# A change to a kernel

A Trainium2 kernel in raw Bass. Each change is traced through the code before it is run; then its result is given, and at the end why.

## The inputs

From the reference program:

~~~python
D_MODEL = 1024
BATCH = 1
SEQ = 2048
DEPTH = 2
CHUNK = 64
D_MIX = D_MODEL
N_GROUPS = 4
GROUP_W = D_MIX // N_GROUPS
HEAD_DIM = 64
N_HEADS_G = GROUP_W // HEAD_DIM
FOX_BLOCK = 128
SWA_WINDOW = 128
SWA_CHUNKS = SWA_WINDOW // CHUNK
SWA_KV_HEADS = 2
KV_W = SWA_KV_HEADS * HEAD_DIM
RWKV_LORA = 64
RWKV_PRE = 3 * GROUP_W + 2 * RWKV_LORA
CONV_WIDTH = 3
ROPE_THETA = 10000.0
EPS = 1e-6
RWKV_LN_EPS = 64e-5
IN_COLS = (GROUP_W, GROUP_W, GROUP_W, N_HEADS_G, GROUP_W,
           RWKV_PRE, GROUP_W,
           GROUP_W, KV_W, KV_W, GROUP_W,
           GROUP_W, GROUP_W, GROUP_W, GROUP_W)
D_IN = 3 * GROUP_W + N_HEADS_G + GROUP_W + RWKV_PRE + GROUP_W + GROUP_W + 2 * KV_W + GROUP_W + 4 * GROUP_W
kernel_name = "hybrid_fox_rwkv7_swa_shortconv_trunk"
_drawn_inputs = setup_inputs
def setup_inputs(seed: int = 0) -> dict:
    key = jax.random.key(seed)
    ks = jax.random.split(key, 24)
    f32 = jnp.float32
    L = DEPTH
    def nrm(k, shape, scale):
        return jax.random.normal(k, shape, f32) * scale
    return {
        "x": nrm(ks[0], (BATCH, SEQ, D_MODEL), 1.0),
        "norm_g": 1.0 + nrm(ks[1], (L, D_MODEL), 0.02),
        "w_in": nrm(ks[2], (L, D_MODEL, D_IN), D_MODEL ** -0.5),
        "fox_b_f": 2.0 + nrm(ks[3], (L, N_HEADS_G), 0.5),
        "fox_q_norm": 1.0 + nrm(ks[4], (L, HEAD_DIM), 0.02),
        "fox_k_norm": 1.0 + nrm(ks[5], (L, HEAD_DIM), 0.02),
        "rwkv_mu": jax.random.uniform(ks[6], (L, RWKV_PRE), f32),
        "rwkv_w0": -3.0 + nrm(ks[7], (L, GROUP_W), 0.5),
        "rwkv_w_up": nrm(ks[8], (L, RWKV_LORA, GROUP_W), 0.1 * RWKV_LORA ** -0.5),
        "rwkv_a0": nrm(ks[9], (L, GROUP_W), 0.1),
        "rwkv_a_up": nrm(ks[10], (L, RWKV_LORA, GROUP_W), 0.5 * RWKV_LORA ** -0.5),
        "rwkv_k_k": 0.85 + nrm(ks[11], (L, GROUP_W), 0.05),
        "rwkv_k_a": 1.0 + nrm(ks[12], (L, GROUP_W), 0.05),
        "rwkv_r_k": nrm(ks[13], (L, N_HEADS_G, HEAD_DIM), 0.1),
        "rwkv_ln_g": 1.0 + nrm(ks[14], (L, GROUP_W), 0.02),
        "rwkv_ln_b": nrm(ks[15], (L, GROUP_W), 0.02),
        "swa_sinks": nrm(ks[16], (L, N_HEADS_G), 0.5),
        "swa_q_norm": 1.0 + nrm(ks[17], (L, HEAD_DIM), 0.02),
        "swa_k_norm": 1.0 + nrm(ks[18], (L, HEAD_DIM), 0.02),
        "conv_w": nrm(ks[19], (L, CONV_WIDTH, GROUP_W), CONV_WIDTH ** -0.5),
        "w_out": nrm(ks[20], (L, D_MIX, D_MODEL), D_MIX ** -0.5),
    }
def setup_inputs(seed=0):
    import zlib
    import numpy as np
    out = dict(_drawn_inputs(seed))
    spreads = {}
    factors = {'fox_q_norm': 8.0,
     'fox_k_norm': 8.0,
     'rwkv_w_up': 8.0,
     'rwkv_a0': 3.029,
     'rwkv_k_k': 4.39,
     'rwkv_ln_g': 7.222,
     'rwkv_ln_b': 6.724,
     'swa_sinks': 8.0,
     'swa_q_norm': 8.0,
     'swa_k_norm': 8.0}
    for name, (base, spread) in spreads.items():
        noise = np.random.default_rng([zlib.crc32(name.encode()), seed]).standard_normal(out[name].shape)
        drawn = base * np.exp(spread * noise) if base else spread * noise
        out[name] = __import__('jax').numpy.asarray(drawn.astype(out[name].dtype))
    for name, factor in factors.items():
        out[name] = (out[name] * factor).astype(out[name].dtype)
    return out
~~~

## The kernel

This version passes the check below. Parts that the changes do not touch are left out, as marked.

~~~python
import concourse.bass as bass
from concourse import mybir
from contextlib import ExitStack
import numpy as np
F32 = mybir.dt.float32
F32R = mybir.dt.float32r
BF16 = mybir.dt.bfloat16
ALU = mybir.AluOpType
ACT = mybir.ActivationFunctionType
AX = mybir.AxisListType
L, T, DM = 2, 2048, 1024
GW, HD, NH = 256, 64, 4
DIN = 3972
KC = DM // 128
TB = 512
NB = T // TB
NT = T // 128
PAD = 64
CH = 64
R_FQ, R_FK, R_FV, R_FF, R_FG = 0, 256, 512, 768, 772
R_PRE, R_RG, R_SQ, R_SK, R_SV, R_SG = 1028, 1924, 2180, 2436, 2564, 2692
# ... lines 22 to 29 left out
class Phase:
# ... lines 31 to 41 left out
    def sem(self, n):
        self.sems.append(self.nc.alloc_semaphore(f"{self.name}_{n}"))
# ... lines 44 to 47 left out
class Projector:
    def __init__(self, P, nc, l, w_in, h_hi, h_lo, projT):
# ... lines 50 to 55 left out
        self.raw_in, self.raw_free, self.whi_rdy = P.sem("raw_in"), P.sem("raw_free"), P.sem("whi_rdy")
# ... lines 57 to 64 left out
    def act_load(self, act, r, m=128):
        act.wait_ge(self.raw_free, 1)
        act.sem_inc(self.raw_free, -1)
        act.dma_start(self.raw[:, :, 0:m], self.wl[:, bass.ds(r, m)].rearrange("(k p) c -> p k c", p=128)).then_inc(self.raw_in, 16)
    def act_split(self, act, q, m=128):
        act.wait_ge(self.raw_in, 16)
        act.sem_inc(self.raw_in, -16)
# ... lines 72 to 112 left out
def phase_project(nc, l, x, w_in, par, consts, projT, h_hi, h_lo):
    with ExitStack() as ctx:
# ... lines 115 to 117 left out
        NX, NG, BT = 4, 3, TB // 128
# ... lines 119 to 132 left out
        def tiles(eng, body):
# ... lines 134 to 139 left out
        def _(sp):
# ... lines 141 to 163 left out
            tiles(sp, body)
# ... lines 165 to 169 left out
        def _(act):
# ... lines 171 to 199 left out
            tiles(act, body)
        @block.gpsimd
        def _(pool):
# ... lines 203 to 210 left out
            tiles(pool, lambda row, q, follows: J.pool_weights(pool, q))
        @block.tensor
        def _(pe):
# ... lines 214 to 236 left out
            tiles(pe, body)
        @block.vector
        def _(v):
# ... lines 240 to 262 left out
            tiles(v, body)
PREP_FILL = (("th", 16), ("lora", 24), ("ssk", 20), ("bs", 36))
SCAN_FILL = (("tok", 7), ("p2", 5), ("s3", 5), ("s4", 4), ("s5", 5), ("s6", 5), ("s7", 6), ("s8", 5), ("s9", 6), ("wz", 6), ("g", 8), ("c0", 10), ("c1", 22), ("y", 2))
assert sum(n for _, n in PREP_FILL) == sum(n for _, n in SCAN_FILL) == 3 * KC * NB
def units_done(plan, stage):
    unit, before = 3 * KC, 0
# ... lines 269 to 272 left out
def phase_rwkv_prep(nc, l, projT, par, lora, consts, rw, pend, w_in, h_hi, h_lo):
    with ExitStack() as ctx:
# ... lines 275 to 289 left out
        names = ("c_in", "half_rdy", "xs_rdy", "v_rdy", "v_st", "th_rdy", "lora_rdy", "t_rdy", "cum_rdy", "exp_rdy", "sqk_rdy", "ssk_rdy", "mx_rdy", "nrm_rdy", "rk_rdy", "bs_rdy", "out_rdy", "out_st", "pend_st")
# ... lines 291 to 303 left out
        def _(sp):
# ... lines 305 to 314 left out
            def body(i, q, row, follows):
                if follows is not None:
                    load(i + 1, 1 - q)
                sp.wait_ge(s["v_rdy"], 1)
                sp.sem_inc(s["v_rdy"], -1)
# ... lines 320 to 337 left out
        def _(v):
# ... lines 339 to 347 left out
            def body(i, q, row, follows):
# ... lines 349 to 359 left out
                ins.then_inc(s["v_rdy"], 1)
# ... lines 361 to 402 left out
        def _(act):
# ... lines 404 to 409 left out
            def body(i, q, row, follows):
# ... lines 411 to 437 left out
                evac("bs")
# ... lines 439 to 446 left out
        def _(pe):
            M = nc.tensor.matmul
            pe.wait_ge(s["c_in"], 64)
            def body(i, q, row, follows):
                tile = J.pe_tile(pe, q)
                def fill(stage):
                    for _ in range(dict(PREP_FILL)[stage]):
# ... lines 454 to 474 left out
                fill("bs")
            units(pe, body)
def phase_rwkv_scan(nc, l, rw, pend, consts, masks, mixT, w_in, projT, h_hi, h_lo):
    with ExitStack() as ctx:
# ... lines 479 to 511 left out
        def tiles(eng, body):
# ... lines 513 to 515 left out
        def _(sp):
# ... lines 517 to 530 left out
            def store(t, row, e):
                for b in range(NB):
                    if b == NB - 1:
                        take(sp, s["y_a"])
                        sp.dma_start(mixT[GW:2 * GW, bass.ds(t * 128, 128)].rearrange("(k p) t -> p k t", p=128), yst[:]).then_inc(s["y_st"], 16)
                    J.sp_store(sp, row, b)
            load(0, 0)
            for t in range(NT):
                if t + 1 < NT:
                    load(t + 1, (t + 1) % 2)
                store(t, R_RG + 128 * t, t % 2)
# ... lines 542 to 545 left out
        def _(pool):
            tiles(pool, lambda t, row, e: J.pool_weights(pool, e))
        @block.tensor
        def _(pe):
# ... lines 550 to 563 left out
            def body(t, row, e):
                tile = J.pe_tile(pe, e)
                def fill(stage):
                    for _ in range(dict(SCAN_FILL)[stage]):
# ... lines 568 to 616 left out
                for c, rdy, done, f in ((0, "s2_d", "s_m", "c0"), (1, "s_d", "s2_m", "c1")):
# ... lines 618 to 627 left out
                    ins.then_inc(s[done], 1)
# ... lines 629 to 634 left out
            tiles(pe, body)
        @block.vector
        def _(v):
# ... lines 638 to 700 left out
            tiles(v, body)
# ... lines 702 to 767 left out
def phase_head_norm(nc, l, projT, par, consts, rope, fa):
    with ExitStack() as ctx:
        P = Phase(nc, ctx, f"hn{l}")
        tiles = [(r * 128, False) for r in range(4)] + [(R_SQ + r * 128, True) for r in range(3)]
        NX, NR = len(tiles), 2 * len(tiles)
        steps = [(4, False), (0, False), (4, True), (5, False), (1, False), (5, True), (6, False), (2, False), (6, True), (3, False)]
        stores = [j for j, turn in steps if turn or not tiles[j][1]]
        pars, gsc = P.sb("pars", [128, NPAR]), P.sb("gsc", [128, NX])
        gather, spread = P.sb("gather", [128, NX, NR]), P.sb("spread", [NR, NX, 128])
# ... lines 777 to 780 left out
        rs, sw = P.sb("rs", [NR, T]), P.sb("sw", [128, T])
        f, g, one, F4 = P.sb("f", [4, T]), P.sb("g", [4, T]), P.sb("one", [4, T]), P.sb("F4", [4, 4, T])
        bk = [P.ps(f"bk{q}", [128, T]) for q in range(2)]
        names = ("c_in", "rope_in", "f_in", "z_rdy", "e_rdy", "cum_rdy", "fhi_rdy", "F_rdy", "F_st", "ss_rdy", "v_rdy", "r_rdy", "bk_rdy", "bk_free", "o_rdy", "st")
# ... lines 785 to 789 left out
        def _(sp):
# ... lines 791 to 793 left out
            sp.dma_start(spread[:], consts[0:NR, C_SPREAD:NCONST].rearrange("p (j c) -> p j c", j=NX)).then_inc(s["c_in"], 16)
            sp.dma_start(perm[:], consts[:, 896:1024]).then_inc(s["c_in"], 16)
            for j, (row, rot) in enumerate(tiles):
# ... lines 797 to 801 left out
            for j in stores:
                sp.wait_ge(s["o_rdy"], 1)
                sp.sem_inc(s["o_rdy"], -1)
                sp.dma_start(projT[tiles[j][0]:tiles[j][0] + 128, PAD:PAD + T], x[j][:]).then_inc(s["st"], 16)
# ... lines 806 to 808 left out
        def _(act):
# ... lines 810 to 825 left out
            act.wait_ge(s["v_rdy"], 1)
            act.sem_inc(s["v_rdy"], -1)
# ... lines 828 to 831 left out
        def _(pe):
# ... lines 833 to 836 left out
            for j in range(NX):
                pe.wait_ge(sq_rdy[j % 2], 1)
                pe.sem_inc(sq_rdy[j % 2], -1)
                for c in range(0, T, TB):
                    ins = M(bk[0][0:NR, c:c + TB], gather[:, j, :], sq[j % 2][:, c:c + TB], start=(j == 0), stop=(j == NX - 1))
# ... lines 842 to 844 left out
            pe.sem_inc(s["r_rdy"], -1)
            for n, (j, turn) in enumerate(steps):
                pe.wait_ge(s["bk_free"], 1)
                pe.sem_inc(s["bk_free"], -1)
                for c in range(0, T, TB):
                    if turn:
                        ins = M(bk[n % 2][:, c:c + TB], perm[:], x[j][:, c:c + TB], start=True, stop=True)
                    else:
                        ins = M(bk[n % 2][:, c:c + TB], spread[:, j, :], rs[:, c:c + TB], start=True, stop=True)
                ins.then_inc(s["bk_rdy"], 1)
        @block.vector
        def _(v):
            V = nc.vector
            v.wait_ge(s["f_in"], 16)
            v.sem_inc(s["f_in"], -16)
            v.wait_ge(s["c_in"], 64)
            V.tensor_scalar(f[:], f[:], pars[0:4, C_BF:C_BF + 1], None, ALU.add)
            v.drain()
            V.scalar_tensor_tensor(g[:], f[:], -1.0, f[:], ALU.mult, ALU.max).then_inc(s["z_rdy"], 1)
            V.tensor_copy(gsc[:], pars[:, C_GN:C_GN + 7])
            v.drain()
            for c in (0, 4):
                V.tensor_scalar(gsc[:, c:c + 2], gsc[:, c:c + 2], HD ** -0.5, None, ALU.mult)
            V.memset(one[:], 1.0)
            V.memset(F4[:, 2:4, :], 1.0)
            v.wait_ge(s["e_rdy"], 1)
            v.sem_inc(s["e_rdy"], -1)
            V.scalar_tensor_tensor(f[:], f[:], 0.0, g[:], ALU.min, ALU.subtract)
            v.drain()
            V.tensor_tensor_scan(g[:], one[:], f[:], 0.0, ALU.mult, ALU.add).then_inc(s["cum_rdy"], 1)
            v.wait_ge(s["fhi_rdy"], 1)
            v.sem_inc(s["fhi_rdy"], -1)
            V.scalar_tensor_tensor(F4[:, 1, :], g[:], -1.0, F4[:, 0, :], ALU.mult, ALU.subtract).then_inc(s["F_rdy"], 1)
            v.wait_ge(s["ss_rdy"], 1)
            v.sem_inc(s["ss_rdy"], -1)
            V.tensor_scalar(rs[:], bk[0][0:NR, :], 1.0 / HD, EPS, ALU.mult, ALU.add).then_inc(s["v_rdy"], 1)
            v.drain().then_inc(s["bk_free"], 2)
            for n, (j, turn) in enumerate(steps):
                v.wait_ge(s["bk_rdy"], 1)
                v.sem_inc(s["bk_rdy"], -1)
                if turn:
                    if j == 4:
                        v.wait_ge(s["rope_in"], 16)
                        v.sem_inc(s["rope_in"], -16)
                    v.drain()
                    V.tensor_tensor(sw[:], bk[n % 2][:], cs[:, 1, :], ALU.mult).then_inc(s["bk_free"], 1)
                    V.tensor_tensor(x[j][:], x[j][:], cs[:, 0, :], ALU.mult)
                    v.drain()
                    V.tensor_tensor(x[j][:], x[j][:], sw[:], ALU.add).then_inc(s["o_rdy"], 1)
                else:
                    V.scalar_tensor_tensor(x[j][:], x[j][:], gsc[:, j:j + 1], bk[n % 2][:], ALU.mult, ALU.mult).then_inc(s["bk_free"], 1)
                    if not tiles[j][1]:
                        v.drain().then_inc(s["o_rdy"], 1)
def phase_fox(nc, l, projT, fa, consts, mixT):
    with ExitStack() as ctx:
        P = Phase(nc, ctx, f"fx{l}")
        two = range(2)
        NQ, QT = T // TB, TB // 128
        NR = 2 * NQ
        KX = HD + 3
        ident, cm = P.sb("ident", [128, 128]), P.sb("cm", [128, 128])
        identb, cmb = P.sb("identb", [128, 128], BF16), P.sb("cmb", [128, 128], BF16)
        ones = P.sb("ones", [128, HD])
        rq, rk = ([P.sb(f"{n}{h}", [HD, 2, TB]) for h in two] for n in ("rq", "rk"))
        rv = P.sb("rv", [128, 2, TB])
        Q1, K1 = ([[P.sb(f"{n}{p}{h}", [128, T], F32R) for h in two] for p in two] for n in ("qa", "ka"))
        Q2, K2 = ([[P.sb(f"{n}{p}{h}", [KX, T], F32R) for h in two] for p in two] for n in ("qb", "kb"))
        vs = [P.sb(f"vs{p}", [128, NT, 128]) for p in two]
        NP = 4
        prob = [P.sb(f"prob{q}", [128, 2, TB]) for q in range(NP)]
        sumd, sump = ([P.sb(f"{n}{e}", [128, 2, TB]) for e in two] for n in ("sumd", "sump"))
        nm = [P.sb(f"nm{p}", [128, 2, NT, NQ]) for p in two]
        LS = P.sb("LS", [128, QT, KX])
        rl = P.sb("rl", [128, TB])
        yo = P.sb("yo", [128, 2, TB])
        SS = [P.ps(f"SS{q}", [128, 2, TB]) for q in two]
        ST = [P.ps(f"ST{h}", [128, TB]) for h in two]
        O, LT = P.ps("O", [128, TB]), P.ps("LT", [128, TB])
        names = ("c_in", "c_rdy", "a_split", "k_split", "d_split", "p_split", "s_rdy", "m_rdy", "x_rdy",
                 "lt_rdy", "lt_free", "l_rdy", "v_rdy", "t_rdy", "p_rdy", "pv_done", "add_d", "add_p", "rl_rdy", "o_free", "rl_free", "yo_rdy")
# ... lines 925 to 955 stand in the diff
                    order.append(turns.pop(0)[1])
            ahead(len(stat[0]))
# ... lines 958 to 964 stand in the diff
                    if R > 0 and j == 0:
# ... lines 966 to 975 stand in the diff
        lt_n = {}
# ... lines 977 to 987 stand in the diff
        def _(sp):
# ... lines 989 to 995 stand in the diff
                p, b = R // NQ, R % NQ
                cols, tok = slice(b * TB, (b + 1) * TB), slice(PAD + b * TB, PAD + (b + 1) * TB)
                if R > 1:
                    sp.wait_ge(s["k_split"], R - 1)
                    sp.wait_ge(s["d_split"], R - 1)
                    sp.wait_ge(s["p_split"], R - 1)
                for h in two:
                    r = (2 * p + h) * HD
                    sp.dma_start(rq[h][:, R % 2], projT[R_FQ + r:R_FQ + r + HD, tok]).then_inc(raw_in[R % 2], 16)
                    sp.dma_start(rk[h][:, R % 2], projT[R_FK + r:R_FK + r + HD, tok]).then_inc(raw_in[R % 2], 16)
                    sp.dma_start(K2[p][h][HD:KX, cols].bitcast(F32), fa[4 * (2 * p + h):4 * (2 * p + h) + 3, cols]).then_inc(raw_in[R % 2], 16)
# ... lines 1007 to 1015 stand in the diff
        @block.gpsimd
        def _(pool):
            G = nc.gpsimd
            G.memset(ones[:], 1.0)
            G.memset(LS[:], 1.0)
            pool.drain()
            for p in two:
                for h in two:
                    G.tensor_copy(Q2[p][h][HD:KX, :], LS[HD:KX, 0, 0:1].to_broadcast([KX - HD, T]))
# ... lines 1025 to 1031 stand in the diff
                    for h in two:
                        ins = G.tensor_copy(Q1[p][h][HD:128, Q * TB:(Q + 1) * TB], rq[h][:, R % 2])
                    ins.then_inc(s["p_split"], 1)
                if k == "m":
                    if by_pool(nt):
                        lo = max(0, x - QT * Q) * 128
                        pool.wait_ge(s["p_rdy"], 2 * (nt + 1))
                        pool.drain()
                        if x == 1:
                            if R > 2:
                                pool.wait_ge(s["lt_rdy"], lt_n["u", R - 2])
                            G.tensor_copy(sump[R % 2][:], prob[nt % NP][:]).then_inc(s["add_p"], 1)
                        else:
                            G.tensor_tensor(sump[R % 2][:, :, lo:TB], sump[R % 2][:, :, lo:TB], prob[nt % NP][:, :, lo:TB], ALU.add).then_inc(s["add_p"], 1)
                    nt += 1
        @block.tensor
        def _(pe):
            M, Tr = nc.tensor.matmul, nc.tensor.transpose
            pe.wait_ge(s["c_in"], 32)
            pe.wait_ge(s["c_rdy"], 2)
# ... lines 1052 to 1058 stand in the diff
                    pe.wait_ge(s["o_free"], R)
                for h in two:
# ... lines 1061 to 1067 stand in the diff
                        pe.wait_ge(s["lt_free"], lt_n[k, R] - 1)
                    for j in range(QT):
                        ins = Tr(LT[:, j * 128:(j + 1) * 128], rv[:, R % 2, j * 128:(j + 1) * 128], ident[:])
                    ins.then_inc(s["lt_rdy"], 1)
                if k == "s":
# ... lines 1073 to 1080 stand in the diff
                        ins = M(SS[ns % 2][:, h, 0:w], Q2[p][h][0:HD + 2, t * 128:(t + 1) * 128], K2[p][h][0:HD + 2, c * TB:c * TB + w], start=True, stop=(c < Q))
                        if c == Q:
                            ins = M(SS[ns % 2][:, h, w - 128:w], identb[:], cmb[:], start=False, stop=True)
                    ins.then_inc(s["s_rdy"], 1)
                    ns += 1
                if k == "l":
                    pe.wait_ge(s["x_rdy"], R + 1)
                    pe.wait_ge(s["lt_free"], lt_n[k, R] - 1)
                    for j in range(QT):
                        ins = Tr(LT[0:KX, j * 128:(j + 1) * 128], LS[:, j, :], ident[:])
                    ins.then_inc(s["lt_rdy"], 1)
                if k == "m":
# ... lines 1093 to 1103 stand in the diff
                        o, a, b = ST[h][:, lo:TB], slice(x * 128, (x + 1) * 128), slice(Q * TB + lo, (Q + 1) * TB)
                        M(o, K1[p][h][:, a], Q1[p][h][:, b], start=True, stop=False)
                        ins = M(o, K2[p][h][:, a], Q2[p][h][:, b], start=False, stop=not diag)
                        if diag:
                            ins = M(ST[h][:, lo:lo + 128], cmb[:], identb[:], start=False, stop=True)
                        ins.then_inc(s["t_rdy"], 1)
                    if late is not None:
                        values(*late)
                    late = (R, x, nt)
                    nt += 1
                if k == "o" and R == NR - 1:
                    values(*late)
                if k == "u":
                    n = last[R] - 1
                    pe.wait_ge(s["add_d"], adds_d[n])
                    if Q > 0:
                        pe.wait_ge(s["add_p"], adds_p[n])
                    pe.wait_ge(s["lt_free"], lt_n[k, R] - 1)
                    for h in two:
                        ins = M(LT[64 * h:64 * h + 64, :], ones[:], sumd[R % 2][:, h, :], start=True, stop=(Q == 0))
                    if Q > 0:
                        for h in two:
                            ins = M(LT[64 * h:64 * h + 64, :], ones[:], sump[R % 2][:, h, :], start=False, stop=True)
                    ins.then_inc(s["lt_rdy"], 1)
        @block.vector
        def _(v):
            V = nc.vector
            v.wait_ge(s["c_in"], 32)
            V.tensor_copy(identb[:], ident[:])
            V.tensor_copy(cmb[:], cm[:])
            v.drain().then_inc(s["c_rdy"], 1)
            ns = nt = 0
            late = None
# ... lines 1137 to 1143 stand in the diff
                    if R > 1:
                        v.wait_ge(s["lt_rdy"], lt_n["u", R - 2])
                    V.tensor_copy(sumd[R % 2][:], prob[i % NP][:]).then_inc(s["add_d"], 1)
                else:
# ... lines 1148 to 1154 stand in the diff
                    V.tensor_tensor(Q1[p][h][0:HD, c], rq[h][:, R % 2], Q2[p][h][0:HD, c].bitcast(F32), ALU.subtract)
                    ins = V.tensor_tensor(K1[p][h][HD:128, c], rk[h][:, R % 2], K2[p][h][0:HD, c].bitcast(F32), ALU.subtract)
                    if h == 1:
                        ins.then_inc(s["d_split"], 1)
                if k == "v":
                    v.wait_ge(s["lt_rdy"], lt_n[k, R])
                    V.tensor_copy(vs[p][:, QT * Q:QT * Q + QT, :], LT[:].rearrange("p (j c) -> p j c", j=QT)).then_inc(s["lt_free"], 1)
                    v.drain().then_inc(s["v_rdy"], 1)
                if k == "s":
                    t, c = stat[Q][x]
                    v.wait_ge(s["s_rdy"], ns + 1)
                    V.tensor_reduce(nm[p][:, :, t, c:c + 1], SS[ns % 2][:, :, 0:width(t, c)], AX.X, ALU.max, negate=True).then_inc(s["m_rdy"], 1)
                    ns += 1
                if k == "x":
                    if R > 0:
                        v.wait_ge(s["lt_rdy"], lt_n["l", R - 1])
                    v.drain()
                    for h in two:
                        a = (HD + 2, HD // 2 + 2)[h]
                        ins = V.tensor_reduce(LS[:, :, a:a + 1].rearrange("p t o -> p (t o)"), nm[p][:, h, QT * Q:QT * Q + QT, 0:Q + 1], AX.X, ALU.min)
                    ins.then_inc(s["x_rdy"], 1)
                if k == "m":
                    if late is not None:
                        add(*late)
                    late = (R, x, nt)
                    nt += 1
                if k == "o":
                    if R == NR - 1:
                        add(*late)
                if k == "u":
                    v.wait_ge(s["rl_rdy"], R + 1)
                    v.wait_ge(s["o_free"], R + 1)
                    V.tensor_tensor(yo[:, R % 2], yo[:, R % 2], rl[:], ALU.mult).then_inc(s["rl_free"], 1)
                    v.drain().then_inc(s["yo_rdy"], 1)
        @block.scalar
        def _(act):
            A = nc.scalar.activation
            nc.scalar.preload_act_table_set("natural_log_exp_and_others")
            nt = 0
            late = None
            def inverse(R):
                act.wait_ge(s["lt_rdy"], lt_n["u", R])
                if R > 0:
                    act.wait_ge(s["rl_free"], R)
                A(rl[:], LT[:], ACT.Ln).then_inc(s["lt_free"], 1)
# ... lines 1200 to 1206 stand in the diff
                    if R == 0:
                        act.wait_ge(s["c_rdy"], 2)
                    A(Q2[p][x][0:HD, c], rq[x][:, R % 2], ACT.Copy)
                    ins = A(K2[p][x][0:HD, c], rk[x][:, R % 2], ACT.Copy)
                    if x == 1:
                        act.drain().then_inc(s["a_split"], 1)
                if k == "r" and x == 2:
                    for h in two:
                        ins = A(K1[p][h][0:HD, c], rk[h][:, R % 2], ACT.Copy)
                    ins.then_inc(s["k_split"], 1)
                if k == "l":
                    act.wait_ge(s["lt_rdy"], lt_n[k, R])
                    for h in two:
                        a = (HD, HD // 2)[h]
                        ins = A(Q2[p][h][HD:KX, c], LT[a:a + 3, :], ACT.Copy)
                    ins.then_inc(s["lt_free"], 1)
                    act.drain().then_inc(s["l_rdy"], 1)
                if k == "o":
                    act.wait_ge(s["pv_done"], last[R])
                    if R > 1:
                        act.wait_ge(yo_st[R % 2], 16 * (R // 2))
                    A(yo[:, R % 2], O[:], ACT.Copy).then_inc(s["o_free"], 1)
                if k == "m":
                    lo = max(0, x - QT * Q) * 128
                    if nt >= NP:
                        act.wait_ge(s["pv_done"], nt - NP + 1)
                        act.wait_ge(s["add_d"], adds_d[nt - NP])
                        if adds_p[nt - NP]:
                            act.wait_ge(s["add_p"], adds_p[nt - NP])
                    for h in two:
                        act.wait_ge(s["t_rdy"], 2 * nt + 1 + h)
                        A(prob[nt % NP][:, h, lo:TB], ST[h][:, lo:TB], ACT.Exp).then_inc(s["p_rdy"], 1)
                    nt += 1
                if k == "u":
                    inverse(R)
def phase_swa_out(nc, l, projT, rw, par, consts, mixT, w_out, source, target):
    with ExitStack() as ctx:
        P = Phase(nc, ctx, f"so{l}")
        two = range(2)
        half = [slice(0, 64), slice(64, 128)]
        GC = 4
        B = GC * CH
        N = T // B
        KO = (0, 1, 2, 3, 6, 7, 4, 5)
        PAIRS = KO[0::2]
        wo_hi, wo_lo = P.sb("wo_hi", [128, KC, DM], F32R), P.sb("wo_lo", [128, KC, DM], F32R)
        NW = 5
        raw = [P.sb(f"raw{i}", [128, DM]) for i in range(NW)]
        ident, pars = P.sb("ident", [128, 128]), P.sb("pars", [128, NPAR])
        identb, none = P.sb("identb", [128, 128], BF16), P.sb("none", [128, CH], BF16)
        sink = P.sb("sink", [128, 2, 1])
        q = [P.sb(f"q{e}", [128, 2, B]) for e in two]
        k, v = ([P.sb(f"{n}{e}", [128, PAD + B]) for e in two] for n in ("k", "v"))
        va, pt = P.sb("va", [128, GC, 128]), P.sb("pt", [128, 2, GC, 128])
        pr = [P.sb(f"pr{e}", [128, 2, GC, 128]) for e in two]
        mx, es, ls = ([P.sb(f"{n}{e}", [128, 2, GC]) for e in two] for n in ("mx", "es", "ls"))
        y, g = ([P.sb(f"{n}{e}", [128, KC, B]) for e in two] for n in ("y", "g"))
        cv = [P.sb(f"cv{e}", [128, 3, 2, B + 2]) for e in two]
        bv = [P.sb(f"bv{e}", [128, 2, B]) for e in two]
        th = P.sb("th", [128, KC, B])
        m_hi, m_lo = ([P.sb(f"{n}{e}", [128, KC, B], F32R) for e in two] for n in ("m_hi", "m_lo"))
        NS = 4
        stage = [P.sb(f"stage{d}", [128, TB]) for d in range(NS)]
        S, PT = P.ps("S", [128, 2, GC, 128]), P.ps("PT", [128, 2, GC, 128])
        O, VT = P.ps("O", [128, GC, 2, CH]), P.ps("VT", [128, GC, 128])
        acc = [P.ps(f"acc{e}", [128, TB]) for e in two]
        names = ("c_in", "c_rdy", "s_rdy", "s_free", "x_rdy", "e_rdy", "l_rdy", "p_rdy", "t_rdy", "t_ev", "v_tr", "v_ev", "o_rdy", "o_ev",
                 "th_rdy", "g_rdy", "bv_rdy", "mix_rdy", "hi_rdy", "lo_rdy", "whi_rdy", "wlo_d", "wlo_p", "acc_rdy", "acc_free", "out_rdy")
        s = {n: P.sem(n) for n in names}
        a_in, g_in, y_in, cv_in = ([P.sem(f"{n}{e}") for e in two] for n in ("a_in", "g_in", "y_in", "cv_in"))
        w_in = [P.sem(f"w_in{c}") for c in range(KC)]
        x_in, x_st = ([P.sem(f"{n}{d}") for d in range(NS)] for n in ("x_in", "x_st"))
        block = ctx.enter_context(nc.Block())
        periods = range(-1, N)
        def by_pool(i):
            return i % 2 == 1
        @block.sync
        def _(sp):
            def load_attention(n):
                e = n % 2
# ... lines 1287 to 1289 left out
                sp.dma_start(k[e][:], projT[R_SK:R_SK + 128, n * B:n * B + PAD + B]).then_inc(a_in[e], 16)
                for h in two:
                    sp.dma_start(q[e][half[h]], projT[R_SQ + 128 * h:R_SQ + 128 * h + 128, PAD + n * B:PAD + (n + 1) * B].rearrange("(q c) t -> c q t", c=64)).then_inc(a_in[e], 16)
                sp.dma_start(v[e][:], projT[R_SV:R_SV + 128, n * B:n * B + PAD + B]).then_inc(a_in[e], 16)
            def load_rest(n):
                e, tok = n % 2, slice(n * B, (n + 1) * B)
                if n > 1:
                    sp.wait_ge(s["lo_rdy"], 4 * (n - 1))
                for i, r in enumerate((R_CB, R_CC, R_CX)):
                    sp.dma_start(cv[e][:, i], projT[r:r + GW, n * B + PAD - 2:(n + 1) * B + PAD].rearrange("(k p) t -> p k t", p=128)).then_inc(cv_in[e], 16)
                for i, r in ((0, R_FG), (2, R_RG), (6, R_CG)):
                    sp.dma_start(g[e][:, i:i + 2, :], projT[r:r + GW, PAD + n * B:PAD + (n + 1) * B].rearrange("(k p) t -> p k t", p=128)).then_inc(g_in[e], 16)
                for h in two:
                    sp.dma_start(g[e][half[h], 4:6, :], projT[R_SG + 128 * h:R_SG + 128 * h + 128, PAD + n * B:PAD + (n + 1) * B].rearrange("(q c) t -> c q t", c=64)).then_inc(g_in[e], 16)
                sp.dma_start(y[e][:, 0:4, :], mixT[0:512, tok].rearrange("(k p) t -> p k t", p=128)).then_inc(y_in[e], 16)
                sp.dma_start(bv[e][:], rw[5 * GW:6 * GW, tok].rearrange("(k p) t -> p k t", p=128)).then_inc(y_in[e], 16)
            def part(x, n, d):
                return x[n * B + d // 2 * 128:n * B + (d // 2 + 1) * 128, d % 2 * TB:(d % 2 + 1) * TB]
# ... lines 1308 to 1311 left out
            def store(n, d):
                sp.wait_ge(s["out_rdy"], NS * n + d + 1)
                sp.dma_start(part(target, n, d), stage[d][:]).then_inc(x_st[d], 16)
# ... lines 1315 to 1324 left out
            for n in range(N):
                if n + 2 < N:
                    load_rest(n + 2)
                for d in range(NS):
                    store(n, d)
# ... lines 1330 to 1439 left out
        def _(pe):
# ... lines 1441 to 1457 left out
            def turns(n):
# ... lines 1459 to 1495 left out
            for n in periods:
                if n >= 0:
                    product(n, 0)
                if n + 1 < N:
                    turns(n + 1)
# ... lines 1501 to 1511 left out
        def _(ve):
# ... lines 1513 to 1543 left out
            def convolve(n):
# ... lines 1545 to 1550 left out
                for p in two:
                    V.tensor_scalar(y_[:, 6 + p, :], cv_[:, 1, p, 2:B + 2], pars[:, C_CW + 4 + p:C_CW + 5 + p], None, ALU.mult)
                for w in (1, 0):
                    ve.drain()
                    for p in two:
                        V.scalar_tensor_tensor(y_[:, 6 + p, :], cv_[:, 1, p, w:B + w], pars[:, C_CW + 2 * w + p:C_CW + 2 * w + p + 1], y_[:, 6 + p, :], ALU.mult, ALU.add)
                ve.drain()
                V.tensor_tensor(y_[:, 6:8, :], y_[:, 6:8, :], cv_[:, 0, :, 2:B + 2], ALU.mult)
# ... lines 1559 to 1612 left out
def hybrid_trunk(nc, x, w_in, w_out, par, lora, consts, masks, rope, out, layers=L, debug=None):
    def dram(n, shape):
        return nc.dram_tensor(n, shape, F32, kind="ExternalOutput" if debug else "Internal").ap()
# ... lines 1616 to 1670 left out
def kernel(**inputs):
# ... lines 1672 to 1681 left out
    args = [nc.dram_tensor(n, v.shape, F32, kind="ExternalInput").ap() for n, v in feeds.items()]
    args.append(nc.dram_tensor("out", (T, DM), F32, kind="ExternalOutput").ap())
# ... lines 1684 to 1686 left out
~~~

## The check

Each version is built for the chip and then run in the instruction-level simulator with its race detector on. The run must end, and the outputs must be finite and agree with the reference within bounds. A version can fail by a data race, a semaphore race, a deadlock, NaN or inf, wrong values, a read of memory that it has not written, or a refusal by the build. The simulator fills memory that was never written with NaN and refuses most reads of bytes that still belong to an earlier tile. The race detector takes semaphore waits and drains, with what follows from them, as order. Queue order serves between TensorE's matmuls and transposes, except in the row-tile case below; on another engine it does not order a compute instruction's write after an earlier compute instruction's read, whatever the distance. It also counts as data races, when nothing orders them, two engines on one PSUM bank and 32-partition quadrant, reads included; two matmuls from different row tiles of one tiling mode into one bank and quadrant; and two Pool instructions in which different Q7 cores both read or both write the same 16 partitions, the cores being counted from each operand's start partition. A wait on an engine's compute instruction covers its earlier compute instructions. Most reads of SBUF or PSUM bytes last written under another tensor's name are refused, padding included.

## Change 1, to the kernel above

~~~diff
--- before.py
+++ after.py
@@ -925,31 +925,39 @@
         s = {n: P.sem(n) for n in names}
         raw_in, v_in, yo_st = ([P.sem(f"{n}{b}") for b in two] for n in ("raw_in", "v_in", "yo_st"))
         block = ctx.enter_context(nc.Block())
+        rounds = [(0, Q) for Q in range(NQ)] + [(1, NQ - 1 - Q) for Q in range(NQ)]
+        blocks = [min(R + 1, NQ) if R < NQ else 2 * NQ for R in range(NR)]
         stat = [[(t, c) for t in range(QT * Q, QT * Q + QT) for c in range(Q + 1)] for Q in range(NQ)]
         keys = [QT * Q + QT for Q in range(NQ)]
         def width(t, c):
             return min(TB, (t + 1) * 128 - c * TB)
         def plan():
             beside = [("r", 0, i) for i in range(4)] + [("v", 0, 0)]
+            splits = [(R, [("r", B, i) for B in bs for i in range(4)]) for R, bs in ((0, (1,)), (1, (2,)), (2, (3, 4)), (3, (5, 6, 7)))]
+            splits = dict(splits)
             for R in range(NR):
-                n = len(stat[R % NQ])
+                n, todo = len(stat[rounds[R][1]]), splits.get(R, [])
                 for i in range(n):
-                    if R + 1 < NR and i >= n - 4:
-                        beside.append(("r", R + 1, i - n + 4))
+                    if todo and i >= n - len(splits[R]):
+                        beside.append(todo.pop(0))
+                        if beside[-1][2] == 3:
+                            beside.append(("v", beside[-1][1], 0))
                     beside.append(("s", R, i))
                 beside.append(("x", R, 0))
-                if R + 1 < NR:
-                    beside.append(("v", R + 1, 0))
             turns, order, done, ns, nm = [], [], 0, 0, 0
-            total = sum(len(stat[R % NQ]) for R in range(NR))
+            total = sum(len(stat[Q]) for p, Q in rounds)
+            start = [sum(keys[Q] for p, Q in rounds[:R]) for R in range(NR)]
+            due = [sum(len(stat[Q]) for p, Q in rounds[:R + 1]) for R in range(NR)]
             def ahead(goal):
                 nonlocal done, ns
                 while done < len(beside) and (ns < goal or beside[done][0] == "x"):
+                    if beside[done][0] == "x" and turns:
+                        order.append(turns.pop(0)[1])
                     order.append(beside[done])
                     ns += beside[done][0] == "s"
                     if beside[done][0] == "x":
                         r = beside[done][1]
-                        turns.append((min(nm + 4, max(nm, sum(keys[i % NQ] for i in range(r)) - 1)), ("l", r, 0)))
+                        turns.append((min(nm + 4, max(nm, start[r] - 1)), ("l", r, 0)))
                     done += 1
             def turned(now):
                 while turns and turns[0][0] <= now:
@@ -958,7 +966,7 @@
             turned(1)
             ahead(len(stat[0]) + 3)
             for R in range(NR):
-                for j in range(keys[R % NQ]):
+                for j in range(keys[rounds[R][1]]):
                     turned(nm)
                     order.append(("m", R, j))
                     nm += 1
@@ -966,10 +974,11 @@
                         order.append(("o", R - 1, 0))
                     if R > 0 and j == 2:
                         order.append(("u", R - 1, 0))
-                    goal = len(stat[0]) + 3 + min(nm, 24) * 3 // 2 + max(0, nm - 24) * 19 // 20
+                    goal = 0
                     for r in range(1, NR):
-                        if nm >= sum(keys[i % NQ] for i in range(r)) - 4:
-                            goal = max(goal, sum(len(stat[i % NQ]) for i in range(r + 1)))
+                        if nm + 4 >= start[r - 1]:
+                            goal = due[r - 1] + (due[r] - due[r - 1]) * min(1, (nm + 4 - start[r - 1]) / (start[r] - start[r - 1]))
+                    goal = int(goal)
                     ahead(min(total, goal))
             return order + [("o", NR - 1, 0), ("u", NR - 1, 0)]
         order = plan()
@@ -977,11 +986,11 @@
         for k, R, x in order:
             if k in "lvu":
                 lt_n[k, R] = len(lt_n) + 1
-        tiles = [(R, j) for R in range(NR) for j in range(keys[R % NQ])]
-        last = [sum(keys[r % NQ] for r in range(R + 1)) for R in range(NR)]
+        tiles = [(R, j) for R in range(NR) for j in range(keys[rounds[R][1]])]
+        last = [sum(keys[Q] for p, Q in rounds[:R + 1]) for R in range(NR)]
         def by_pool(n):
             R, j = tiles[n]
-            return R % NQ > 0 and j % 2 == 1
+            return rounds[R][1] > 0 and j % 2 == 1
         adds_p = [sum(by_pool(i) for i in range(n + 1)) for n in range(len(tiles))]
         adds_d = [n + 1 - adds_p[n] for n in range(len(tiles))]
         @block.sync
@@ -989,7 +998,7 @@
             sp.dma_start(ident[:], consts[:, 0:128]).then_inc(s["c_in"], 16)
             sp.dma_start(cm[:], consts[:, 1024:1152]).then_inc(s["c_in"], 16)
             def store(R):
-                p, Q = R // NQ, R % NQ
+                p, Q = rounds[R]
                 sp.wait_ge(s["yo_rdy"], R + 1)
                 sp.dma_start(mixT[2 * p * HD:2 * p * HD + 128, Q * TB:(Q + 1) * TB], yo[:, R % 2]).then_inc(yo_st[R % 2], 16)
             for R in range(NR):
@@ -1007,9 +1016,9 @@
                 if R > 1:
                     sp.wait_ge(s["lt_rdy"], lt_n["v", R - 2])
                 sp.dma_start(rv[:, R % 2], projT[R_FV + 2 * p * HD:R_FV + 2 * p * HD + 128, tok]).then_inc(v_in[R % 2], 16)
-                if R > 3:
-                    store(R - 4)
-            for R in range(NR - 4, NR):
+                if R == 5:
+                    store(0)
+            for R in range(1, NR):
                 store(R)
             for q in two:
                 sp.wait_ge(yo_st[q], 16 * NQ)
@@ -1025,7 +1034,7 @@
             pool.drain().then_inc(s["c_rdy"], 1)
             nt = 0
             for k, R, x in order:
-                p, Q = R // NQ, R % NQ
+                p, Q = divmod(R, NQ) if k in "rv" else rounds[R]
                 if k == "r" and x == 0:
                     pool.wait_ge(raw_in[R % 2], 96 * (R // 2 + 1))
                     pool.drain()
@@ -1052,7 +1061,7 @@
             ns = nt = 0
             late = None
             def values(R, j, i):
-                p, Q = R // NQ, R % NQ
+                p, Q = rounds[R]
                 lo = max(0, j - QT * Q) * 128
                 pe.wait_ge(s["p_rdy"], 2 * (i + 1))
                 if j == 0 and R > 0:
@@ -1061,7 +1070,7 @@
                     ins = M(O[64 * h:64 * h + 64, lo:TB], vs[p][:, j, 64 * h:64 * h + 64], prob[i % NP][:, h, lo:TB], start=(j == 0), stop=(j == keys[Q] - 1))
                 ins.then_inc(s["pv_done"], 1)
             for k, R, x in order:
-                p, Q = R // NQ, R % NQ
+                p, Q = divmod(R, NQ) if k in "rv" else rounds[R]
                 if k == "v":
                     pe.wait_ge(v_in[R % 2], 16 * (R // 2 + 1))
                     if lt_n[k, R] > 1:
@@ -1073,8 +1082,10 @@
                     t, c = stat[Q][x]
                     w = width(t, c)
                     if x == 0:
-                        pe.wait_ge(s["a_split"], R + 1)
-                        pe.wait_ge(raw_in[R % 2], 96 * (R // 2 + 1))
+                        pe.wait_ge(s["a_split"], blocks[R])
+                        pe.wait_ge(raw_in[0], 96 * ((blocks[R] + 1) // 2))
+                        if blocks[R] > 1:
+                            pe.wait_ge(raw_in[1], 96 * (blocks[R] // 2))
                     if ns > 1:
                         pe.wait_ge(s["m_rdy"], ns - 1)
                     for h in two:
@@ -1093,11 +1104,11 @@
                     lo = max(0, x - QT * Q) * 128
                     diag = x >= QT * Q
                     if x == 0:
-                        pe.wait_ge(s["k_split"], R + 1)
-                        pe.wait_ge(s["d_split"], R + 1)
-                        pe.wait_ge(s["p_split"], R + 1)
+                        pe.wait_ge(s["k_split"], blocks[R])
+                        pe.wait_ge(s["d_split"], blocks[R])
+                        pe.wait_ge(s["p_split"], blocks[R])
                         pe.wait_ge(s["l_rdy"], R + 1)
-                        pe.wait_ge(s["v_rdy"], R + 1)
+                        pe.wait_ge(s["v_rdy"], blocks[R])
                     for h in two:
                         if nt > 0:
                             pe.wait_ge(s["p_rdy"], 2 * nt - 1 + h)
@@ -1137,7 +1148,7 @@
             def add(R, j, i):
                 if by_pool(i):
                     return
-                Q = R % NQ
+                Q = rounds[R][1]
                 lo = max(0, j - QT * Q) * 128
                 v.wait_ge(s["p_rdy"], 2 * (i + 1))
                 if j == 0:
@@ -1148,7 +1159,7 @@
                     v.drain()
                     V.tensor_tensor(sumd[R % 2][:, :, lo:TB], sumd[R % 2][:, :, lo:TB], prob[i % NP][:, :, lo:TB], ALU.add).then_inc(s["add_d"], 1)
             for k, R, x in order:
-                p, Q = R // NQ, R % NQ
+                p, Q = divmod(R, NQ) if k in "rv" else rounds[R]
                 if k == "r" and x > 1:
                     c, h = slice(Q * TB, (Q + 1) * TB), x - 2
                     v.wait_ge(s["a_split"], R + 1)
@@ -1200,7 +1211,7 @@
                 act.drain()
                 A(rl[:], rl[:], ACT.Exp, scale=-1.0).then_inc(s["rl_rdy"], 1)
             for k, R, x in order:
-                p, Q = R // NQ, R % NQ
+                p, Q = divmod(R, NQ) if k in "rv" else rounds[R]
                 c = slice(Q * TB, (Q + 1) * TB)
                 if k == "r" and x < 2:
                     act.wait_ge(raw_in[R % 2], 96 * (R // 2 + 1))
~~~

### Trace

1. Diff in order.
 - `rounds` and `blocks` are added before `plan`; `plan` gets `splits`, `start` and `due`, a new `beside` order and a new `goal`.
 - `tiles`, `last` and `by_pool` use `rounds`.
 - SP: `store` uses `rounds`; `store(0)` moves after load 5, and stores 1..7 come after all loads.
 - Pool, PE, DVE and ACT: `p, Q` comes from `divmod` for "r"/"v", else from `rounds`.
 - PE: waits on `a_split`, `raw_in`, `k_split`, `d_split`, `p_split` and `v_rdy` use `blocks[R]`.
 - No tensor or PSUM bank is added.

2. Constants. `rounds` = (0,0),(0,1),(0,2),(0,3),(1,3),(1,2),(1,1),(1,0). `blocks` = 1,2,3,4,8,8,8,8. Keys per round and stats per round are both 4,8,12,16,16,12,8,4. So `start` = 0,4,12,24,40,56,68,76 and `due` = 4,12,24,40,56,68,76,80, with total 80.

3. Does the aliasing in `todo.pop(0)` lose splits? `todo` is the same list as `splits[R]`, so `len(splits[R])` shrinks with each pop. Round 0: n=4, length 4; i=0 meets 0>=0, then length 3 and i=1 meets 1>=1, up to i=3 with length 1. Round 2: n=12, length 8, starts at i=4 and stays level. Round 3: n=16, length 12, i=4..15. All items are popped, and for R>=4 `todo` is empty, so `splits[R]` is never indexed. Each "v" follows its block's fourth "r". Closed.

4. Does every block precede its users? Blocks 1, 2, 3-4 and 5-7 sit in the stat runs of rounds 0, 1, 2 and 3. `s(1)` needs 2 blocks, `s(2)` 3, `s(3)` 4 (block 4 is already present too), `s(4)` 8. Every one is placed before the first "s" of its user. For pair 1, Q=3 reads all four blocks 4..7, which `blocks[4]`=8 covers.

5. Is the `goal` enough for each round's stats and "l"? Start: `ahead(4)` emits r0, v0, r1 mixed with s0, v1, x0; the turn for l0 is min(4,0)=0, and `turned(1)` emits it. `ahead(7)` adds three of s1. After m(0,0), nm=1: r=1 gives 12, r=2 gives 12+12/8=13.5, so 13; s1 ends, and x1 sets l1 at min(5,3)=3. At nm=3 `turned` emits l1 before the fourth key of round 0, hence before m(1,0). Middle: at nm=8, r=2 reaches 24 exactly and r=3 gives 24+0, so x2 appears; its l2 turn is min(12,11)=11, before nm=12. Last: at nm=72 the goal is 80, x7 appears, and l7 is due at 75, before start 76. The pop placed before a new "x" also keeps l(R-1) ahead of x(R), as the DVE wait on `lt_n["l", R - 1]` needs.

6. Do the SP loads and stores block each other? Load R waits for `k_split`, `d_split` and `p_split` >= R-1, the splits of block R-2, then `lt_n["v", R - 2]`. After load 5, `store(0)` waits `yo_rdy` 1, which needs u(0). u(0) is appended after m(1,2), nm=7, where goal is at most 22. The first r6 comes after r5 inside round 3's stats, at ns>28, and at nm=8 the goal is only 24. So u(0) precedes r6 on every engine, and load 6 can come. Loads 6 and 7 need blocks 4 and 5 split, which the order gives before r6 and r7.

7. Does ACT "o" stall on late stores? o(2) (nm=25) waits `yo_st[0]` 16, met by `store(0)`, already past by step 6. o(3) (nm=41) waits `yo_st[1]` 16, that is `store(1)` after load 7, whose block 5 is split by nm=20. o(4) needs 32, `store(2)`, whose u(2) is in round 3. Through o(7), which needs `store(5)`, each required "u" is a round earlier. The final waits are 64 on each, four stores per slot. No cycle.

8. `raw_in` on PE: each block gives six DMAs of 16, so 96. For `blocks`=1 PE waits `raw_in[0]`>=96; for 3, 192 and 96; for 8, 384 and 384. Could mixed increments meet a value? The DMA page of the Trainium skill warns that two DMAs in flight on one semaphore can fill each other's count. Block R+2 is issued only after block R's splits, which ACT and Pool start after the full 96 of block R. All six DMAs of one block are awaited together. Closed.

9. LT bank: "l", "v" and "u" are numbered in `order`, and PE waits `lt_free` >= number-1 before each write. The increments come from DVE for "v" and ACT for "l"/"u", but each follows its own `lt_rdy`, so they are chained. v1 now precedes l0; v1 is still numbered and DVE meets it in the same place. This also keeps the engines off one PSUM bank at once, the collision the PSUM page describes.

10. Are other buffers overwritten early? "l" writes Q2 rows HD:KX for its own (p,Q) columns; stats of round R read only those `t` columns as stationary, and x(R) waits every `s_rdy`. K2 loads, Q1/K1 splits and `vs` writes touch only the block's columns. `nm[p]` slots are distinct by t. `rq`/`rk` slots are guarded by step 6, and `rv` by `lt_rdy`. ACT uses `c` from `divmod` for "r" and from `rounds` for "l"; DVE and Pool select in the same way.

11. Sums: `sumd[R % 2]` at j=0 waits u(R-2). Pool's `sump` runs in rounds 1..6; R=1 and R=2 are first users of their slots, and R=3..6 wait u(R-2). At x=1, lo=0 for Q>=1, so the copy initialises the full slot. Round 7 has Q=0: `by_pool` is false, and PE "u" takes `stop=(Q == 0)`. Round 4 takes Pool adds with Q=3, matched by the PE branch. `adds_d` and `adds_p` follow `tiles`. u(R-1) after j=2 exists in round 7 (4 keys), and the late add and late value of the previous round's last key run at m(R,0). No mismatch.

12. O: values(R,0) runs at m(R,1) after o(R-1), and waits `o_free` R. o(R-1) waits `pv_done` `last[R-1]`, whose matmuls run at m(R,0). The order holds for all rounds, and `m(R,0)` has `v_rdy` >= `blocks[R]` before `vs` is read.

13. Weighing: no fault was found. The riskiest new access is PE's round-4 stats and products over blocks 4..7, closed by `pe.wait_ge(s["a_split"], blocks[R])` with its `raw_in` pair and by the k/d/p/v waits at `blocks[R]`. The riskiest blocking is `store(0)` before load 6, closed by u(0) at nm=7. Arithmetic per tile is unchanged. The forecast is a pass.

Verdict before the run: it passes the check (chance of passing: 90 in 100).

### Result

The version passed the check. It also gave the right result on a Trainium2 chip.

## Why change 1 passed

A near version deadlocked:

~~~text
DeadlockException: Deadlock detected!
simulate(): machine quiescent with 27 timeline(s) still parked — deadlock:
  core 0 I-12527: parked on SemWait { wait: SyncWait { sync_type: semaphore, id: 121, ant_name: Some("fx0_yo_rdy"), wait_mode: sem_ge_imm, wait_value: Some(3), wait_reg: None }, receive_overhead_ns: 0 }
  core 0 I-12611: parked on SemWait { wait: SyncWait { sync_type: semaphore, id: 123, ant_name: Some("fx0_raw_in1"), wait_mode: sem_ge_imm, wait_value: Some(384), wait_reg: None }, receive_overhead_ns: 8 }
[cut]
~~~

From that version to this one:

~~~diff
--- before.py
+++ after.py
@@ -1017,7 +1017,7 @@
                     sp.wait_ge(s["lt_rdy"], lt_n["v", R - 2])
                 sp.dma_start(rv[:, R % 2], projT[R_FV + 2 * p * HD:R_FV + 2 * p * HD + 128, tok]).then_inc(v_in[R % 2], 16)
-                if R > 3:
-                    store(R - 4)
-            for R in range(NR - 4, NR):
+                if R == 5:
+                    store(0)
+            for R in range(1, NR):
                 store(R)
             for q in two:
~~~

The easiest place to break was the SP queue, where a `store` that blocks also holds back later loads. All twelve splits of blocks 5, 6 and 7 sit in `beside` among round 3's stats. By the printed `goal`, `("r", 7, 0)` enters `order` after nm=18. `("u", 2, 0)` comes only after m(3,2), nm=27.

The near version ran `store(R - 4)` after each load with `R > 3`, so `store(2)` stood between loads 6 and 7. `store(2)` waits `yo_rdy` >= 3, which needs u(2). Load 7 brings `raw_in[1]` to 384, which the r7 splits need, and u(2) stands behind those splits.

The message matches: I-12527 is parked on `fx0_yo_rdy` at 3, I-12611 on `fx0_raw_in1` at 384. It does not name the second engine. Likely it is one running r7; PE's wait before s(4,0) asks the same value.

`if R == 5:` with `store(0)` keeps loads 6 and 7 free of this. `store(0)` needs only u(0), at nm=7, before any r6. `store(1)` to `store(7)` follow all loads. The deciding rule comes from the code: SP executes its waits in program order, and the awaited increment must not depend on an instruction queued behind the wait.

The trace in hindsight. The forecast was right. Step 6 decided it: it placed u(0) at nm=7 before r6 and saw that loads 6 and 7 come without a further store. Step 7 then covered the late stores.

One loose claim is false: step 7, "each required "u" is a round earlier". o(4) is emitted in round 5 and needs u(2), emitted in round 3, two rounds earlier; the margin is larger than stated. The other recounted goals hold: 12 then 13 at nm=1, 24 at nm=8, 80 at nm=72.

The pass settles that no wait in `phase_fox` is circular in the simulator; the chip run gave the right result. No step rested on left-out lines.

To carry over. When loads are needed earlier in an engine's order than before, check each blocking store between them on the same queue: the event it waits for must come, in the consumers' order, before the first use of any load queued behind it.
